# A change to a kernel

A Trainium2 kernel in raw Bass for eight cores. Each change is traced through the code before it is run; then its result is given, and at the end why.

## The inputs

From the reference program:

~~~python
D_MODEL = 1024
BATCH = 8
SEQ = 2048
DEPTH = 2
DEC_BATCH = 128
DEC_SEQ = 4
PAST_LEN = 16384
PAGE_SIZE = 128
N_MIXERS = 2
N_RET_LAYERS = (DEPTH + 1) // 2
N_SWA_LAYERS = DEPTH // 2
RET_HEADS = 4
RET_DK = 256
RET_DV = 512
RET_CHUNK = 128
SWA_Q_HEADS = 16
SWA_KV_HEADS = 4
SWA_GROUP = SWA_Q_HEADS // SWA_KV_HEADS
SWA_HEAD_DIM = 64
WINDOW = 128
SWA_BLOCK = 128
ROPE_THETA = 10000.0
D_FF = -(-8 * D_MODEL // (3 * 256)) * 256
EPS = 1e-6
kernel_name = "retnet_swa_sink_hybrid_step"
F32 = jnp.float32
def setup_inputs(seed: int = 0) -> dict:
    key = jax.random.key(seed)
    ks = jax.random.split(key, 16)
    nrm = lambda k, shape, scale: jax.random.normal(k, shape, F32) * scale
    ret_in_w = 2 * RET_HEADS * RET_DK + 2 * RET_HEADS * RET_DV
    swa_in_w = (SWA_Q_HEADS + 2 * SWA_KV_HEADS) * SWA_HEAD_DIM
    buf = min(WINDOW, PAST_LEN)
    return {
        "x_prompt": nrm(ks[0], (BATCH, SEQ, D_MODEL), 1.0),
        "x_sample": nrm(ks[1], (DEC_BATCH, DEC_SEQ, D_MODEL), 1.0),
        "state_ret": nrm(ks[2], (N_RET_LAYERS, DEC_BATCH, RET_HEADS, RET_DK, RET_DV), 0.3),
        "cache_swa_k": nrm(ks[3], (N_SWA_LAYERS, DEC_BATCH, buf, SWA_KV_HEADS, SWA_HEAD_DIM), 1.0),
        "cache_swa_v": nrm(ks[4], (N_SWA_LAYERS, DEC_BATCH, buf, SWA_KV_HEADS, SWA_HEAD_DIM), 1.0),
        "norm_mix": 1.0 + nrm(ks[5], (DEPTH, D_MODEL), 0.02),
        "norm_ffn": 1.0 + nrm(ks[6], (DEPTH, D_MODEL), 0.02),
        "w_ret_in": nrm(ks[7], (N_RET_LAYERS, D_MODEL, ret_in_w), D_MODEL ** -0.5),
        "w_ret_out": nrm(ks[8], (N_RET_LAYERS, RET_HEADS * RET_DV, D_MODEL), (RET_HEADS * RET_DV) ** -0.5),
        "w_swa_in": nrm(ks[9], (N_SWA_LAYERS, D_MODEL, swa_in_w), D_MODEL ** -0.5),
        "w_swa_out": nrm(ks[10], (N_SWA_LAYERS, SWA_Q_HEADS * SWA_HEAD_DIM, D_MODEL), (SWA_Q_HEADS * SWA_HEAD_DIM) ** -0.5),
        "swa_q_norm": 1.0 + nrm(ks[11], (N_SWA_LAYERS, SWA_HEAD_DIM), 0.02),
        "swa_k_norm": 1.0 + nrm(ks[12], (N_SWA_LAYERS, SWA_HEAD_DIM), 0.02),
        "swa_sinks": nrm(ks[13], (N_SWA_LAYERS, SWA_Q_HEADS), 1.0),
        "w_ffn_in": nrm(ks[14], (DEPTH, D_MODEL, 2 * D_FF), D_MODEL ** -0.5),
        "w_ffn_out": nrm(ks[15], (DEPTH, D_FF, D_MODEL), D_FF ** -0.5),
    }
~~~

## The kernel

This version passes the check below. Parts that the changes do not touch are left out, as marked.

~~~python
from contextlib import ExitStack
import itertools
import numpy as np
import concourse.bass as bass
import concourse.mybir as mybir
from concourse.bass_utils import run_bass_kernel_spmd
F32 = mybir.dt.float32
BF16 = mybir.dt.bfloat16
AF = mybir.ActivationFunctionType
ALU = mybir.AluOpType
AX = mybir.AxisListType
ENGS = ("pe", "act", "dve", "pool", "sp")
D = 1024
SEQ = 2048
NT = 16
NS = 64
NB = 16
TS = 4
PAST = 16384
RH, RDK, RDV = 4, 256, 512
QH, KVH, HD = 16, 4, 64
DFF = 2816
NU = DFF // 128
EPS = 1e-6
TOKS = SEQ + NS
LOOK = {"pe": 48, "act": 32, "dve": 32, "pool": 24, "sp": 24}
WINDOW = {"pe": 4000, "act": 4000, "dve": 4000, "pool": 4000, "sp": 1500}
LAT = {"pe": 0.28, "act": 0.12, "dve": 0.12, "pool": 0.15, "sp": 0.1}
SAME = {"pe": 0.0, "act": 0.06, "dve": 0.06, "pool": 0.1, "sp": 0.0}
# ... lines 30 to 35 stand in the diff
                 "know", "prio", "nbytes")
    def __init__(self, eng, emit):
        self.eng = eng
        self.emit = emit
        self.deps = []
# ... lines 41 to 43 left out
        self.slot = None
# ... lines 45 to 50 left out
        self.tbl = None
# ... lines 52 to 60 left out
        self.vid = vid
# ... lines 62 to 71 left out
        self.vb = vb
        self.fn = fn
        self.shape = fn(0).shape
# ... lines 75 to 77 left out
    def rearrange(self, pat, **kw):
        f = self.fn
        return PV(self.vb, lambda b: f(b).rearrange(pat, **kw))
    def unsqueeze(self, d):
        f = self.fn
        return PV(self.vb, lambda b: f(b).unsqueeze(d))
    def broadcast_to(self, shp):
        f = self.fn
        return PV(self.vb, lambda b: f(b).broadcast_to(shp))
# ... lines 87 to 90 left out
class Prog:
# ... lines 92 to 95 left out
        self.readers = {}
# ... lines 97 to 103 left out
        self.region = 0
        self.bias = 0
# ... lines 106 to 130 left out
    def _track(self, op, reads, writes):
        deps = op.deps
        for k in reads:
            self._first_touch(k, deps)
            w = self.last_w.get(k)
            if w is not None:
                deps.append(w)
            self.readers.setdefault(k, []).append(op)
        for k in writes:
            self._first_touch(k, deps)
            w = self.last_w.get(k)
            if w is not None:
                deps.append(w)
            rs = self.readers.get(k)
            if rs:
# ... lines 146 to 148 left out
    def op(self, eng, emit, reads=(), writes=(), after=(), dur=0.3, tbl=None):
        o = Op(eng, emit)
        o.dur = dur
        o.tbl = tbl
# ... lines 153 to 166 left out
    def dma(self, eng, out, in_, slot, reads=(), writes=(), new_gen=True, after=(), **kw):
        def emit(e, out=out, in_=in_, kw=kw):
            return e.dma_start(out=out, in_=in_, **kw)
        o = Op(eng, emit)
        o.is_dma = True
        self.nseq += 1
        o.seq = self.nseq
        o.prio = self.nseq + self.bias
        nb = 4
        for d_ in out.shape:
            nb *= d_
        o.nbytes = nb
        o.idx = len(self.ops[eng])
        self.ops[eng].append(o)
        o.deps.extend(after)
        c = self.slot_cnt.get(slot, 0)
        if new_gen:
            o.pre_slot_wait = c
        o.slot = slot
        o.cnt = c + 1
        self.slot_cnt[slot] = c + 1
        self._track(o, reads, writes)
        return o
# ... lines 190 to 216 left out
    def schedule(self):
# ... lines 218 to 223 left out
        for o in sorted(allops, key=lambda x: x.seq):
# ... lines 225 to 234 left out
            for d in ds.values():
                succ[id(d)].append((o, o.is_dma and d.is_dma and d in extra and d not in o.deps and o.pre_slot_wait == 0))
# ... lines 237 to 258 left out
        place = {v.vid: i for i, v in enumerate(vbs)}
        oldest = [0]
# ... lines 261 to 275 left out
        def decide(e):
# ... lines 277 to 282 left out
            held = 1 << 60
            for v in pins:
                if v.phys is None:
                    held = v.vid
# ... lines 287 to 289 left out
            for p, sq, i in few:
# ... lines 291 to 293 left out
                r = ready[i]
                if e == "pe" and o.reg and any(regs[g] for g in regs if g < o.reg):
                    continue
# ... lines 297 to 303 stand in the diff
                        if mk not in slot_memo:
                            slot_memo[mk] = bank_slot(*mk)
                        t, b = slot_memo[mk]
                        if t is None:
# ... lines 308 to 312 left out
                st = max(now, r)
# ... lines 314 to 323 left out
        while done < total:
# ... lines 325 to 333 left out
            if pick is None:
                left = {e: len(cand[e]) for e in ENGS}
                print("oldest", oldest[0], vbs[oldest[0]].n)
                dn = set(id(x) for e2 in ENGS for x in order[e2])
# ... lines 338 to 401 left out
    def build(self, resched=True):
# ... lines 403 to 409 left out
        while moved:
            moved = False
            for e in ENGS:
                ops = self.ops[e]
                kn = known[e]
                while ptr[e] < len(ops):
# ... lines 416 to 439 left out
                    for k, v in sorted(need.items(), key=lambda kv: -(via[kv[0]].seq if kv[0] in via else 0)):
# ... lines 441 to 443 left out
                        o.waits.append((k, v))
# ... lines 445 to 526 left out
    tt = np.tile(np.arange(TS, dtype=np.float32), NB)
# ... lines 528 to 565 left out
class Builder:
    swa_blocks = NT
    dbg = frozenset()
# ... lines 569 to 573 left out
        self.P = Prog(nc)
        self.din = {}
        self.dout = {}
# ... lines 577 to 581 left out
        self.dout[name] = self.nc.dram_tensor(name, list(shape), F32, kind="ExternalOutput").ap()
# ... lines 583 to 589 left out
    def alloc(self, name, free_shape, dtype, at=None):
        esz = 2 if dtype == BF16 else 4
        n = int(np.prod(free_shape))
        size = (n * esz + 63) // 64 * 64
        if at is None:
            off = self._find(size)
        else:
            off = at
        assert off + size <= self.R_total, ("SBUF overflow", name, off, size, self.R_total)
        for (o2, s2) in self.live.values():
            assert off + size <= o2 or o2 + s2 <= off, ("overlap live", name)
        self.live[name] = (off, size)
        self.peak = max(getattr(self, "peak", 0), off + size)
        inh = []
        for (o2, s2, n2) in self.freed:
            if not (off + size <= o2 or o2 + s2 <= off):
                inh.extend(self.P.all_ops_of(n2))
        if inh:
            self.P.inherit[name] = inh
        assert name not in self.P.keys_of, ("buffer name reused", name)
        v = self.R[:, off // 4:(off + size) // 4]
        if dtype == BF16:
            v = v.bitcast(BF16)
        v = v[:, 0:n]
        if len(free_shape) == 2:
            v = v.rearrange("p (a b) -> p a b", a=free_shape[0])
        elif len(free_shape) == 3:
            v = v.rearrange("p (a b c) -> p a b c", a=free_shape[0], b=free_shape[1])
        elif len(free_shape) == 4:
            v = v.rearrange("p (a b c d) -> p a b c d", a=free_shape[0], b=free_shape[1], c=free_shape[2])
        return v
# ... lines 621 to 628 left out
    def free(self, *names):
        for name in names:
            off, size = self.live.pop(name)
            self.freed.append((off, size, name))
    @staticmethod
    def _fsz(ap):
        n = 1
        for d_ in ap.shape[1:]:
            n *= d_
        return n
    def mm(self, out, lhsT, rhs, start, stop, reads, writes):
        return self.P.op("pe", lambda e: e.matmul(real(out), lhsT=lhsT, rhs=rhs, start=start, stop=stop), reads, writes,
                         dur=max(0.029, self._fsz(out) * 0.000422))
    def tr(self, out, in_, ident, reads, writes):
        return self.P.op("pe", lambda e: e.transpose(out=real(out), in_=in_, identity=ident), reads, writes, dur=0.06)
    _TBL = {"Silu": "silu", "Sqrt": "sqrt", "Exp": "exp", "Ln": "exp"}
    def act(self, out, in_, func, reads, writes, **kw):
        tbl = self._TBL.get(getattr(func, "name", str(func)).split(".")[-1])
# ... lines 647 to 653 stand in the diff
        if op1 is None:
            return self.P.op(eng, lambda e: e.tensor_scalar(out=out, in0=real(in0), scalar1=s1, scalar2=None, op0=op0), reads, writes,
                             dur=self._vd(out, eng))
        return self.P.op(eng, lambda e: e.tensor_scalar(out=out, in0=real(in0), scalar1=s1, scalar2=s2, op0=op0, op1=op1), reads, writes,
                         dur=self._vd(out, eng))
    def stt(self, out, in0, scalar, in1, op0, op1, reads, writes, eng="dve"):
        return self.P.op(eng, lambda e: e.scalar_tensor_tensor(out=out, in0=real(in0), scalar=scalar, in1=real(in1), op0=op0, op1=op1), reads, writes,
                         dur=self._vd(out, eng))
    def cp(self, out, in_, reads, writes, eng="dve"):
        return self.P.op(eng, lambda e: e.tensor_copy(out=out, in_=real(in_)), reads, writes, dur=self._vd(out, eng))
    def recip(self, out, in_, reads, writes):
        return self.P.op("dve", lambda e: e.reciprocal(out=out, in_=real(in_)), reads, writes, dur=self._vd(out, "dve"))
    def memset(self, ap, val, writes, eng="dve"):
        return self.P.op(eng, lambda e: e.memset(ap, val), (), writes, dur=0.1 + self._fsz(ap) / 2000.0)
    def reduce(self, out, in_, op, reads, writes):
        return self.P.op("dve", lambda e: e.tensor_reduce(out=out, in_=in_, axis=AX.X, op=op), reads, writes,
                         dur=0.12 + self._fsz(in_) / 900.0)
    def init_psum(self):
        self.PS = self.P.psum("PS", [128, 8, 512], F32)
    def bank(self, n=1, pin=False):
        vid = len(self.P.vb_of)
        vb = VBank(vid, n, pin)
        self.P.vb_of[vid] = vb
        return (vb, 0), [("ps", vid, j) for j in range(n)]
    def psf(self, i, n=1):
        vb, j = i
        PS = self.PS
        return PV(vb, lambda b: PS[:, b + j:b + j + n, :].rearrange("p a b -> p (a b)"))
    def psb(self, i):
        vb, j = i
# ... lines 684 to 689 stand in the diff
    def plan_weights(self):
        d = self.din
# ... lines 692 to 697 left out
        only = self.only
# ... lines 699 to 726 left out
        for i, (name, shp, src) in enumerate(pieces):
# ... lines 728 to 742 left out
    def resolve_evictions(self):
        for op, name in self.evictions:
            key = ("W", name)
            w = self.P.last_w.get(key)
            rs = self.P.readers.get(key, [])
# ... lines 748 to 751 left out
    def norm_setup(self):
        P = self.P
        self.gainT = self.alloc("gainT", [4, 8], F32)
        srcs = [("norm_mix", 0), ("norm_ffn", 0), ("norm_mix", 1), ("norm_ffn", 1)]
        for i, (nm, l) in enumerate(srcs):
            P.dma("sp", self.gainT[:, i, :], self.din[nm][l:l + 1, :].rearrange("o (c p) -> p (o c)", p=128), slot="gT",
                  writes=["gainT"], new_gen=False, allow_slow_non_contiguous=True)
        self.hbs = [self.alloc(f"hb{i}", [D], BF16) for i in range(2)]
# ... lines 760 to 766 stand in the diff
            self.norm_cnt += 1
            self.norm_ctx[t] = i
            hb, hk = self.hbs[i], f"hb{i}"
            st = self.nst[:, i, :]
# ... lines 771 to 784 stand in the diff
            bi, bk = self.bank()
            pb = self.psb(bi).rearrange("p (a b) -> p a b", a=8)
            for c in range(8):
                self.tr(pb[:, c, 0:n], hb[0:n, c * 128:(c + 1) * 128], self.ident[0:n, 0:n], [hk, "ident"], bk)
            self.tt(self.HT[:, :, t * 128:t * 128 + n], pb[:, :, 0:n], self.gainT[:, gi, :].unsqueeze(2).broadcast_to([128, 8, n]), ALU.mult,
                    bk + ["gainT"], [("HT", t)])
    def retention(self, next_norm):
        P = self.P
# ... lines 793 to 795 left out
        A = self.alloc
# ... lines 797 to 805 left out
        ta = A("ta", [512], F32); tb = A("tb", [512], F32)
# ... lines 807 to 809 left out
        gated = A("gated", [512], BF16); oTg = A("oTg", [4, 128], BF16)
# ... lines 811 to 821 left out
        HT, X, ident = self.HT, self.X, self.ident
# ... lines 823 to 825 left out
        def rope(ps_i, keys, n, tok0, out, outkey, scale):
            x1 = self.psf(ps_i)[:, 0:n]; x2 = self.psf((ps_i[0], ps_i[1] + 1))[:, 0:n]
            cs = rcos[:, tok0:tok0 + n]; sn = rsin[:, tok0:tok0 + n]
# ... lines 829 to 835 left out
        def proj_fm(wname, n, tok0, htkeys):
            bi, bk = self.bank(2)
# ... lines 838 to 843 left out
        def proj_tm(wname, n, tok0, htkeys):
            bi, bk = self.bank(1)
            w = self.W[wname]
            for dc in range(8):
                self.mm(self.psf(bi)[0:n, :], HT[:, dc, tok0:tok0 + n], w[:, dc, :], dc == 0, dc == 7,
                        [self.wkey[wname]] + htkeys, bk)
            return bi, bk
        def gn_elem(n, o_bank, o_keys, sgbuf, sgkey):
# ... lines 852 to 860 stand in the diff
            ti, tk = self.bank()
            pb = self.psb(ti).rearrange("p (a b) -> p a b", a=8)
            for ec in range(4):
                self.tr(pb[:, ec, 0:n], gated[0:n, ec * 128:(ec + 1) * 128], ident[0:n, 0:n], ["gated", "ident"], tk)
            self.act(oTg[:, :, 0:n], pb[:, 0:4, 0:n], AF.Copy, tk, ["oTg"])
        def gn_out(h, n, xt):
            yi, yk = self.bank(2)
# ... lines 868 to 880 left out
        for h in range(RH):
# ... lines 882 to 889 left out
            bi, bk = proj_fm(f"rq{h}", NS, SEQ, st_keys)
            rope(bi, bk, NS, SEQ, qr_s, "qr_s", 1.0)
            bi, bk = proj_fm(f"rk{h}", NS, SEQ, st_keys)
# ... lines 893 to 1002 left out
            gn_out(h, NS, NT)
        self.free("rcos", "rsin", "decT", "qrow", "kcol", "sdec", "rowmask", "qr0", "qr1", "kr0", "kr1", "qd0", "qd1", "ta", "tb",
                  "vc0", "vc1", "sg4", "sTm0", "sTm1", "ktok0", "ktok1", "gated", "oTg", "Sf", "Sb", "rst", "qr_s", "kr_s", "qd_s",
                  "v_s", "sg_s", "ktok_s", "sTm_s", "qpad0", "qpad1", "kpad0", "kpad1", "S0_0", "S0_1", "S0b")
# ... lines 1007 to 1015 stand in the diff
        uidx = 0
        for gi, G in enumerate(FFN_GROUPS):
            wg, wu, wo = self.W[f"fg{l}_{gi}"], self.W[f"fu{l}_{gi}"], self.W[f"fo{l}_{gi}"]
            kg, ku, ko = self.wkey[f"fg{l}_{gi}"], self.wkey[f"fu{l}_{gi}"], self.wkey[f"fo{l}_{gi}"]
            for si, (tok0, n, htk) in enumerate(tiles):
                ab = aT[si % 2]; abk = f"aT{t}{si % 2}"
# ... lines 1022 to 1036 left out
                for tt_ in range((n + 127) // 128):
                    m = min(128, n - tt_ * 128)
                    xt = (tok0 // 128 + tt_) if tok0 < SEQ else NT
                    yi, yk = self.bank(2)
# ... lines 1041 to 1048 left out
                    if last and gi == ng - 1:
                        if xt < NT:
                            P.dma("sp", self.dout["yp"][xt * 128:(xt + 1) * 128, :], xv, slot="yo", reads=[("X", xt)], new_gen=False)
                        else:
# ... lines 1053 to 1073 stand in the diff
                for g_ in range(2):
                    hd = 4 * hk_ + 2 * g_ + hf
                    col = hk_ * 4 + hf * 2 + g_
# ... lines 1077 to 1152 stand in the diff
            def vdst(ps, bk):
                self.act(vb[:, :, 0:64], ps[:, 256:512].rearrange("p (a b) -> p a b", a=4), AF.Copy, bk, [vbk])
                if n_ == NT - 1:
# ... lines 1156 to 1261 stand in the diff
        P.dma("sp", vs_out[:, 0:124, :], cv[:, 4:128, :], slot="vso")
        self.free("vf", "vaug0", "vaug1", "vaug2", "qT0", "qT1", "kTd0", "kTd1", "kTd2", "pT0", "pT1", "o_n", "oT", "dn")
        vfs = A("vfs", [256], F32); vdn = A("vdn", [4, 2, 64], BF16)
        qT_s = A("qT_s", [8, NS], BF16); kTd_s = A("kTd_s", [4, NS], BF16)
        pn = A("pn", [16, NS], BF16)
# ... lines 1267 to 1291 stand in the diff
            for hk_ in range(4):
                self.mm(self.psf((si[0], si[1] + hf))[0:NS, hk_ * 128:(hk_ + 1) * 128], kTd_s[hf * 64:(hf + 1) * 64, hk_, :],
                        qT_s[hf * 64:(hf + 1) * 64, 2 * hk_:2 * hk_ + 2, :], True, True, ["kTd_s", "qT_s"], [sk_[hf]])
        for hk_ in range(4):
# ... lines 1296 to 1307 left out
        for hk_ in range(4):
# ... lines 1309 to 1315 left out
        for b in range(NB):
# ... lines 1317 to 1336 left out
            for hf in range(2):
                self.act(pc4[:, :, hf, :], self.psf((si[0], si[1] + hf))[:, 0:32].rearrange("p (k x) -> p k x", k=4), AF.Exp, [sk_[hf]], [pck],
                         scale=HD ** -0.5)
# ... lines 1340 to 1347 left out
        for hk_ in range(4):
# ... lines 1349 to 1353 left out
        for hk_ in range(4):
# ... lines 1355 to 1359 left out
        for hf2 in range(2):
            yi, yk = self.bank(2)
            for hf in range(2):
                idx = 0
                for hk_ in range(4):
                    for g_ in range(2):
                        cch = 2 * hk_ + g_
                        lh = o_sn[hf * 64:(hf + 1) * 64, hk_ * 4 + hf * 2 + g_, :]
                        self.mm(self.psf((yi[0], yi[1] + hf))[0:NS, :], lh, wso[hf * 64:(hf + 1) * 64, cch, hf2 * 512:(hf2 + 1) * 512],
                                idx == 0, idx == 7, ["o_sn", kso], [yk[hf]])
                        idx += 1
            xh = xv[:, hf2 * 512:(hf2 + 1) * 512]
# ... lines 1372 to 1379 stand in the diff
        P = self.P
        inp, outp = self.inp, self.outp
        inp("xp", [SEQ, D]); inp("xs", [NS, D]); inp("state", [NB, RH, RDK, RDV]); inp("ck", [NB, 128, 256]); inp("cv", [NB, 128, 256])
        inp("norm_mix", [2, D]); inp("norm_ffn", [2, D])
# ... lines 1384 to 1390 left out
        st = self.stage
        if isinstance(st, (set, frozenset, tuple, list)):
            self.only = set(st)
        else:
            self.only = set(["ret", "ffn0", "swa", "ffn1"][:min(int(st), 4)])
        self.init_mem(R_F32)
        self.init_psum()
        self.X = self.alloc("Xbuf", [NT + 1, D], F32)
# ... lines 1399 to 1406 stand in the diff
        self.nmask = self.alloc("nmask", [NS], BF16)
        self.rcos = self.alloc("rcos", [TOKS], BF16)
        self.rsin = self.alloc("rsin", [TOKS], BF16)
# ... lines 1410 to 1417 left out
        for t in range(NT):
            xl.append(P.dma("sp", self.X[:, t, :], self.din["xp"][t * 128:(t + 1) * 128, :], slot=("x", t), writes=[("X", t)],
                            after=([xl[t - 4]] if t >= 4 else [])))
# ... lines 1421 to 1427 stand in the diff
        else:
            self.free("rcos", "rsin")
            for t in allt:
                self.norm_tile(1, t)
# ... lines 1432 to 1436 left out
        if "ffn0" in only:
            self.ffn(0, last=False, next_norm=nn(2))
        else:
# ... lines 1440 to 1447 stand in the diff
        if "ffn1" in only:
            self.ffn(1, last=True)
# ... lines 1450 to 1483 left out
    rs = res.results
# ... lines 1485 to 1493 left out
~~~

## The check

Each version is built for the chip and then run in the instruction-level simulator with its race detector on. The run must end, and the outputs must be finite and agree with the reference within bounds. A version can fail by a data race, a semaphore race, a deadlock, NaN or inf, wrong values, a read of memory that it has not written, or a refusal by the build. The simulator fills memory that was never written with NaN and refuses most reads of bytes that still belong to an earlier tile.

## Change 1, to the kernel above

~~~diff
--- before.py
+++ after.py
@@ -30,6 +30,7 @@
 TBL_PEN = 120
 EPS_T = 0.05
 RESERVE = 2
+AHEAD = 12
 DMA_RATE = 190e3
 class Op:
     __slots__ = ("eng", "emit", "deps", "idx", "sig", "sigcnt", "slot", "cnt", "is_dma", "waits", "pre_slot_wait", "seq", "dur", "tbl", "reg", "vbs", "fin",
@@ -297,7 +298,7 @@
                 bad = False
                 for vb in o.vbs:
                     if vb.phys is None:
-                        if vb.vid > held:
+                        if vb.vid > held or place.get(vb.vid, 0) > oldest[0] + AHEAD:
                             bad = True
                             break
                         mk = (vb.n, place.get(vb.vid, -1) == oldest[0])
@@ -647,7 +648,7 @@
         return self.P.op("act", lambda e: e.activation(out=real(out), in_=real(in_), func=func, **kw), reads, writes,
                          dur=(0.38 if "accum_out" in kw else 0.19) + self._fsz(out) * 0.000833, tbl=tbl)
     def _vd(self, out, eng):
-        return 0.2 + self._fsz(out) * 0.0022 if eng == "pool" else 0.15 + self._fsz(out) * 0.00104
+        return 0.25 + self._fsz(out) * 0.0022 if eng == "pool" else 0.15 + self._fsz(out) * 0.00104
     def tt(self, out, in0, in1, op, reads, writes, eng="dve"):
         return self.P.op(eng, lambda e: e.tensor_tensor(out=out, in0=real(in0), in1=real(in1), op=op), reads, writes, dur=self._vd(out, eng))
     def ts(self, out, in0, s1, s2, op0, op1, reads, writes, eng="dve"):
@@ -684,6 +685,7 @@
         PS = self.PS
         return PV(vb, lambda b: PS[:, b + j, :].bitcast(BF16))
 W_ELEMS = 24576
+MASK_POOL = (1, 3)
 FFN_GROUPS = [4, 4, 4, 4, 3, 3]
 R_F32 = 53150
 class Mega(Builder):
@@ -760,7 +762,10 @@
         self.nst = self.alloc("nst", [2, 4], F32)
         self.norm_cnt = 0
         self.norm_ctx = {}
-    def norm_tile(self, gi, t, part="ab", lnexp=False):
+    def rsq(self, out, in_, n, keys):
+        self.ts(in_, in_, EPS, None, ALU.add, None, keys, keys, eng="pool")
+        self.tt(out, in_, self.mhalf[0:n, :].broadcast_to(list(in_.shape)), ALU.pow, keys + ["mhalf"], keys, eng="pool")
+    def norm_tile(self, gi, t, part="ab"):
         n = 128 if t < NT else NS
         if "a" in part:
             i = self.norm_cnt % 2
@@ -771,14 +776,9 @@
             sk = ("nst", i)
             xk = ("X", t)
             x = self.X[0:n, t, :]
-            self.act(hb[0:n, :], x, AF.Square, [xk], [hk, sk], accum_out=st[0:n, 0:1])
-            if lnexp:
-                self.act(st[0:n, 1:2], st[0:n, 0:1], AF.Ln, [sk, "epsb"], [sk], scale=1.0 / D, bias=self.epsb[0:n, 0:1])
-                self.act(st[0:n, 2:3], st[0:n, 1:2], AF.Exp, [sk], [sk], scale=-0.5)
-            else:
-                self.act(st[0:n, 1:2], st[0:n, 0:1], AF.Sqrt, [sk, "epsb"], [sk], scale=1.0 / D, bias=self.epsb[0:n, 0:1])
-                self.recip(st[0:n, 2:3], st[0:n, 1:2], [sk], [sk])
-            self.ts(hb[0:n, :], x, st[0:n, 2:3], None, ALU.mult, None, [xk, sk], [hk])
+            self.act(hb[0:n, :], x, AF.Square, [xk], [hk, sk], scale=D ** -0.5, accum_out=st[0:n, 0:1])
+            self.rsq(st[0:n, 1:2], st[0:n, 0:1], n, [sk])
+            self.act(hb[0:n, :], x, AF.Copy, [xk, sk], [hk], scale=st[0:n, 1:2])
         if "b" in part:
             i = self.norm_ctx.pop(t)
             hb, hk = self.hbs[i], f"hb{i}"
@@ -852,9 +852,8 @@
             i = gcnt[0] % 2
             gcnt[0] += 1
             r_ = rst[:, i, :]; rk = ("rst", i)
-            self.act(gated[0:n, :], self.psf(o_bank)[0:n, :], AF.Square, o_keys, ["gated", rk], accum_out=r_[0:n, 0:1])
-            self.act(r_[0:n, 1:2], r_[0:n, 0:1], AF.Sqrt, [rk, "epsb"], [rk], scale=1.0 / RDV, bias=self.epsb[0:n, 0:1])
-            self.recip(r_[0:n, 2:3], r_[0:n, 1:2], [rk], [rk])
+            self.act(gated[0:n, :], self.psf(o_bank)[0:n, :], AF.Square, o_keys, ["gated", rk], scale=RDV ** -0.5, accum_out=r_[0:n, 0:1])
+            self.rsq(r_[0:n, 2:3], r_[0:n, 0:1], n, [rk])
             self.stt(gated[0:n, :], self.psf(o_bank)[0:n, :], r_[0:n, 2:3], sgbuf[0:n, :], ALU.mult, ALU.mult,
                      o_keys + [rk, sgkey], ["gated"])
         def gn_tr(n):
@@ -1007,9 +1006,11 @@
     def ffn(self, l, last, next_norm=None):
         P = self.P
         A = self.alloc
-        t = f"f{l}"
-        sgl = [A(f"sgl{t}{i}", [512], BF16) for i in range(2)]
-        aT = [A(f"aT{t}{i}", [4, 512], BF16) for i in range(2)]
+        t = ""
+        if l == 0:
+            self.sgl = [A(f"sgl{i}", [512], BF16) for i in range(2)]
+            self.aT = [A(f"aT{i}", [4, 512], BF16) for i in range(2)]
+        sgl, aT = self.sgl, self.aT
         HT, X = self.HT, self.X
         tiles = [(s * 512, 512, [("HT", 4 * s + i) for i in range(4)]) for s in range(4)] + [(SEQ, NS, [("HT", NT)])]
         ng = len(FFN_GROUPS)
@@ -1053,21 +1054,18 @@
                             P.dma("sp", self.dout["ys"][:, :], xv, slot="yo", reads=[("X", xt)], new_gen=False)
                 for xt in pend_norm:
                     next_norm(xt)
-        self.free(*[f"sgl{t}{i}" for i in range(2)], *[f"aT{t}{i}" for i in range(2)])
     def swa_consts(self):
         P = self.P
         A = self.alloc
         c = self.din
         scos = A("scos", [NT + 1, 32], F32); ssin = A("ssin", [NT + 1, 32], F32)
-        gqk = A("gqk", [20, 64], F32)
+        gq = A("gq", [2, 64], F32)
         esink = A("esink", [16], F32); esinkp = A("esinkp", [16], F32)
         ones = A("ones", [128], BF16)
         P.dma("sp", scos, c["c_scos"][:, :, :], slot="c0", writes=["scos"])
         P.dma("sp", ssin, c["c_ssin"][:, :, :], slot="c1", writes=["ssin"])
-        for hh in range(16):
-            P.dma("sp", gqk[:, hh, :], c["swa_q_norm"][0:1, :].partition_broadcast(128), slot="c5", writes=[("gqk", hh)], new_gen=False)
-        for hh in range(4):
-            P.dma("sp", gqk[:, 16 + hh, :], c["swa_k_norm"][0:1, :].partition_broadcast(128), slot="c5", writes=[("gqk", 16 + hh)], new_gen=False)
+        P.dma("sp", gq[:, 0, :], c["swa_q_norm"][0:1, :].partition_broadcast(128), slot="c5", writes=[("gq", 0)])
+        P.dma("sp", gq[:, 1, :], c["swa_k_norm"][0:1, :].partition_broadcast(128), slot="c8", writes=[("gq", 1)])
         P.dma("sp", esink, c["swa_sinks"][0:1, :].partition_broadcast(128), slot="c6", writes=["esink"])
         for hk_ in range(4):
             for hf in range(2):
@@ -1077,76 +1075,75 @@
                     P.dma("sp", esinkp[:, col:col + 1], c["swa_sinks"][0:1, hd:hd + 1].partition_broadcast(128), slot="c7",
                           writes=[("esinkp", col)], new_gen=False)
         self.memset(ones, 1.0, ["ones"])
-        self.swa_c = (scos, ssin, gqk, esink, esinkp, ones)
+        self.swa_c = (scos, ssin, gq, esink, esinkp, ones)
     def swa(self, next_norm):
         P = self.P
         A = self.alloc
         c = self.din
         HT, X, ident = self.HT, self.X, self.ident
-        scos, ssin, gqk, esink, esinkp, ones = self.swa_c
+        scos, ssin, gq, esink, esinkp, ones = self.swa_c
         band, cmask, nmask = self.band, self.cmask, self.nmask
-        gqk_keys = [("gqk", i) for i in range(20)]
         esp_keys = [("esinkp", i) for i in range(16)]
         self.act(esink, esink, AF.Exp, ["esink"], ["esink"])
         self.act(esinkp, esinkp, AF.Exp, esp_keys, ["esinkp"])
-        qk = A("qk", [20, 64], F32); sq = A("sq", [20, 64], BF16); qkr = A("qkr", [20, 64], F32)
-        ta = A("sta", [20, 32], F32); tb = A("stb", [20, 32], F32)
-        sst = A("sst", [3, 20], F32)
-        q_r = A("q_r", [16, 64], BF16); kdup = A("kdup", [4, 2, 64], BF16)
+        qa = A("qa", [20, 64], F32); qb_ = A("qb_", [20, 64], F32); sq = A("sq", [20, 64], BF16)
+        tabs = [A(f"tabs{i}", [4, 64], F32) for i in range(2)]
+        sst = A("sst", [2, 2, 20], F32)
+        q_rs = [A(f"q_r{i}", [16, 64], BF16) for i in range(1)]; kdups = [A(f"kdup{i}", [4, 2, 64], BF16) for i in range(2)]
+        kf = A("kf", [256], F32)
         vf = A("vf", [256], F32)
         vaug = [A(f"vaug{i}", [4, 65], BF16) for i in range(3)]
         qTs = [A(f"qT{i}", [8, 128], BF16) for i in range(2)]
         kTd = [A(f"kTd{i}", [4, 128], BF16) for i in range(3)]
-        pT = [A(f"pT{i}", [2, 512], BF16) for i in range(2)]
+        pT = [A(f"pT{i}", [2, 4, 128], BF16) for i in range(2)]
         o_n = A("o_n", [16, 64], BF16); oT = A("oT", [8, 128], BF16)
-        dn = A("dn", [2, 4], F32)
+        dn = A("dn", [2, 2, 8], F32)
         for i in range(3):
             self.memset(vaug[i][:, :, 64:65], 1.0, [f"vaug{i}"])
         wsi = [self.W[f"si{j}"] for j in range(3)]
         ksi = [self.wkey[f"si{j}"] for j in range(3)]
         wso, kso = self.W["so"], self.wkey["so"]
-        def front_proj(n, tok0, htk):
+        fcnt = [0]
+        def front(n, tok0, htk, tbl, vdst_ops, kf32):
+            i2 = fcnt[0] % 2
+            fcnt[0] += 1
+            tb_ = tabs[i2]; tbk = f"tabs{i2}"
+            q_r, qrk = q_rs[0], "q_r0"
+            kd, kdk = kdups[i2], f"kdup{i2}"
+            for w in range(2):
+                for j, src in enumerate((scos, ssin)):
+                    self.tt(tb_[0:n, 2 * w + j, :].rearrange("p (a b) -> p a b", a=2), gq[0:n, w, :].rearrange("p (a b) -> p a b", a=2),
+                            src[0:n, tbl, :].unsqueeze(1).broadcast_to([n, 2, 32]), ALU.mult,
+                            [("gq", w), "scos" if j == 0 else "ssin"], [(tbk, 2 * w + j)], eng="pool")
+            b1, bk1 = self.bank(1)
+            for dc in range(8):
+                self.mm(self.psf(b1)[0:n, :], HT[:, dc, tok0:tok0 + n], wsi[2][:, dc, :], dc == 0, dc == 7, [ksi[2]] + htk, bk1)
             b2, bk2 = self.bank(2)
-            b1, bk1 = self.bank(1)
-            bi = [b2, (b2[0], 1), b1]
-            bk = bk2 + bk1
-            for j in range(3):
+            for j in range(2):
                 for dc in range(8):
-                    self.mm(self.psf(bi[j])[0:n, :], HT[:, dc, tok0:tok0 + n], wsi[j][:, dc, :], dc == 0, dc == 7, [ksi[j]] + htk, [bk[j]])
-            return bi, bk
-        def front_parts(n, tbl, bi, bk, vdst_ops):
-            psq = self.psf(bi[0], 2)
-            ps = self.psf(bi[2], 1)
-            qkf = qk.rearrange("p a b -> p (a b)")
-            sqf = sq.rearrange("p a b -> p (a b)")
-            x1 = qk[0:n, :, 0:32]; x2 = qk[0:n, :, 32:64]
-            cs = scos[0:n, tbl, :].unsqueeze(1).broadcast_to([n, 20, 32]); sn = ssin[0:n, tbl, :].unsqueeze(1).broadcast_to([n, 20, 32])
-            def p0():
-                self.act(qkf[0:n, 0:1024], psq[0:n, :], AF.Copy, bk[0:2], ["qk"])
-                self.act(qkf[0:n, 1024:1280], ps[0:n, 0:256], AF.Copy, bk[2:3], ["qk"])
-                vdst_ops(ps, bk[2:3])
-                self.act(sqf[0:n, :], qkf[0:n, :], AF.Square, ["qk"], ["sq"])
-            def p1():
-                self.reduce(sst[0:n, 0, :], sq[0:n], ALU.add, ["sq"], [("sst", 0)])
-                self.act(sst[0:n, 1, :], sst[0:n, 0, :], AF.Ln, [("sst", 0), "epsb"], [("sst", 1)], scale=1.0 / HD, bias=self.epsb[0:n, 0:1])
-                self.act(sst[0:n, 2, :], sst[0:n, 1, :], AF.Exp, [("sst", 1)], [("sst", 2)], scale=-0.5)
-                self.tt(qk[0:n], qk[0:n], sst[0:n, 2, :].unsqueeze(2).broadcast_to([n, 20, 64]), ALU.mult, ["qk", ("sst", 2)], ["qk"])
-                self.tt(qk[0:n], qk[0:n], gqk[0:n], ALU.mult, ["qk"] + gqk_keys, ["qk"])
-            def p2():
-                self.tt(ta[0:n], x1, cs, ALU.mult, ["qk", "scos"], ["sta"])
-                self.tt(tb[0:n], x2, sn, ALU.mult, ["qk", "ssin"], ["stb"])
-                self.tt(qkr[0:n, :, 0:32], ta[0:n], tb[0:n], ALU.subtract, ["sta", "stb"], ["qkr"])
-            def p3():
-                self.tt(ta[0:n], x2, cs, ALU.mult, ["qk", "scos"], ["sta"])
-                self.tt(tb[0:n], x1, sn, ALU.mult, ["qk", "ssin"], ["stb"])
-                self.tt(qkr[0:n, :, 32:64], ta[0:n], tb[0:n], ALU.add, ["sta", "stb"], ["qkr"])
-                self.act(q_r[0:n], qkr[0:n, 0:16, :], AF.Copy, ["qkr"], ["q_r"])
-                self.act(kdup[0:n], qkr[0:n, 16:20, :].unsqueeze(2).broadcast_to([n, 4, 2, 64]), AF.Copy, ["qkr"], ["kdup"])
-            return [p0, p1, p2, p3]
-        def qkv_front(n, tok0, htk, tbl, vdst_ops):
-            bi, bk = front_proj(n, tok0, htk)
-            for p in front_parts(n, tbl, bi, bk, vdst_ops):
-                p()
+                    self.mm(self.psf((b2[0], j))[0:n, :], HT[:, dc, tok0:tok0 + n], wsi[j][:, dc, :], dc == 0, dc == 7, [ksi[j]] + htk, [bk2[j]])
+            pk = self.psf(b1)[0:n, 0:256].rearrange("p (a b) -> p a b", a=4)
+            pq = self.psf(b2, 2)[0:n, :].rearrange("p (a b) -> p a b", a=16)
+            ss, sk = sst[0:n, i2, 0, :], ("sst", i2)
+            rs = sst[0:n, i2, 1, :]
+            self.act(sq[0:n, 16:20, :], pk, AF.Square, bk1, [("sq", 1)], scale=HD ** -0.5)
+            self.act(sq[0:n, 0:16, :], pq, AF.Square, bk2, [("sq", 0)], scale=HD ** -0.5)
+            vdst_ops(self.psf(b1), bk1)
+            for buf, bkey, j in ((qa, "qa", 0), (qb_, "qb_", 1)):
+                self.tt(buf[0:n, 16:20, :], pk, tb_[0:n, 2 + j, :].unsqueeze(1).broadcast_to([n, 4, 64]), ALU.mult, bk1 + [(tbk, 2 + j)], [(bkey, 1)])
+                self.tt(buf[0:n, 0:16, :], pq, tb_[0:n, j, :].unsqueeze(1).broadcast_to([n, 16, 64]), ALU.mult, bk2 + [(tbk, j)], [(bkey, 0)])
+            self.reduce(ss, sq[0:n], ALU.add, [("sq", 0), ("sq", 1)], [sk])
+            self.rsq(rs, ss, n, [sk])
+            al = [("qa", 0), ("qa", 1)]; bl = [("qb_", 0), ("qb_", 1)]
+            self.tt(qa[0:n, :, 0:32], qa[0:n, :, 0:32], qb_[0:n, :, 32:64], ALU.subtract, al + bl, al, eng="pool")
+            self.tt(qa[0:n, :, 32:64], qa[0:n, :, 32:64], qb_[0:n, :, 0:32], ALU.add, al + bl, al, eng="pool")
+            self.tt(kd[0:n], qa[0:n, 16:20, :].unsqueeze(2).broadcast_to([n, 4, 2, 64]),
+                    rs[:, 16:20].unsqueeze(2).unsqueeze(3).broadcast_to([n, 4, 2, 64]), ALU.mult, [("qa", 1), sk], [kdk])
+            self.tt(q_r[0:n], qa[0:n, 0:16, :], rs[:, 0:16].unsqueeze(2).broadcast_to([n, 16, 64]), ALU.mult, [("qa", 0), sk], [qrk])
+            if kf32:
+                self.tt(kf[0:n].rearrange("p (a b) -> p a b", a=4), qa[0:n, 16:20, :], rs[:, 16:20].unsqueeze(2).broadcast_to([n, 4, 64]),
+                        ALU.mult, [("qa", 1), sk], ["kf"])
+            return q_r, qrk, kd, kdk
         nblk = self.swa_blocks
         def mk_vdst(n_):
             vb = vaug[n_ % 3]; vbk = f"vaug{n_ % 3}"
@@ -1156,106 +1153,97 @@
                     self.act(vf, ps[:, 256:512], AF.Copy, bk, ["vf"])
                     P.dma("sp", self.dout["vp"][:, :], vf, slot="vpo", reads=["vf"])
             return vdst
-        def front_tr(n_):
+        def front_tr(n_, fr):
+            q_r, qrk, kd, kdk = fr
             qT = qTs[n_ % 2]; qTk = f"qT{n_ % 2}"
             ktb = kTd[n_ % 3]; ktk = f"kTd{n_ % 3}"
             if n_ == NT - 1:
-                P.dma("sp", self.dout["kp"][:, :], qkr[:, 16:20, :].rearrange("p a b -> p (a b)"), slot="kpo", reads=["qkr"])
+                P.dma("sp", self.dout["kp"][:, :], kf, slot="kpo", reads=["kf"])
+            ti, tk = self.bank()
+            pb = self.psb(ti).rearrange("p (a b) -> p a b", a=8)
+            for hk_ in range(4):
+                self.tr(pb[:, hk_, :], kd[:, hk_, :, :].rearrange("p a b -> p (a b)"), ident, [kdk, "ident"], tk)
+            self.act(ktb, pb[:, 0:4, :], AF.Copy, tk, [ktk])
             ti, tk = self.bank()
             pb = self.psb(ti).rearrange("p (a b) -> p a b", a=8)
             for cc in range(8):
-                self.tr(pb[:, cc, :], q_r[:, 2 * cc:2 * cc + 2, :].rearrange("p a b -> p (a b)"), ident, ["q_r", "ident"], tk)
+                self.tr(pb[:, cc, :], q_r[:, 2 * cc:2 * cc + 2, :].rearrange("p a b -> p (a b)"), ident, [qrk, "ident"], tk)
             self.act(qT, pb, AF.Copy, tk, [qTk])
-            ti, tk = self.bank()
-            pb = self.psb(ti).rearrange("p (a b) -> p a b", a=8)
-            for hk_ in range(4):
-                self.tr(pb[:, hk_, :], kdup[:, hk_, :, :].rearrange("p a b -> p (a b)"), ident, ["kdup", "ident"], tk)
-            self.act(ktb, pb[:, 0:4, :], AF.Copy, tk, [ktk])
         def scores(n_, hk_):
             qT = qTs[n_ % 2]; qTk = f"qT{n_ % 2}"
             kbs = ([n_ - 1] if n_ > 0 else []) + [n_]
             nkb = len(kbs)
+            m0 = 0 if n_ > 0 else 1
             pt = pT[hk_ % 2]; ptk = f"pT{hk_ % 2}"
             si, sk_ = self.bank(2)
             w_ = nkb * 256
             for kbi, kb_ in enumerate(kbs):
                 for hf in range(2):
-                    self.mm(self.psf((si[0], si[1] + hf))[:, kbi * 256:(kbi + 1) * 256],
+                    self.mm(self.psf((si[0], hf))[:, kbi * 256:(kbi + 1) * 256],
                             kTd[kb_ % 3][hf * 64:(hf + 1) * 64, hk_, :], qT[hf * 64:(hf + 1) * 64, 2 * hk_:2 * hk_ + 2, :],
                             True, True, [f"kTd{kb_ % 3}", qTk], [sk_[hf]])
-            m0 = 0 if n_ > 0 else 1
-            for hf in range(2):
-                self.act(pt[:, hf, 0:w_], self.psf((si[0], si[1] + hf))[:, 0:w_], AF.Exp, [sk_[hf]], [ptk], scale=HD ** -0.5)
-                pv4 = pt[:, hf, 0:w_].rearrange("p (k g q) -> p k g q", g=2, q=128)
-                self.tt(pv4, pv4, band[:, m0:m0 + nkb, :].unsqueeze(2).broadcast_to([128, nkb, 2, 128]), ALU.mult, [ptk, "band"], [ptk])
-        def pvnorm(n_, hk_):
+            src = self.psf(si, 2).rearrange("p (h x) -> p h x", h=2)[:, :, 0:w_].rearrange("p h (k x) -> p h k x", k=nkb)
+            dst = pt[:, m0:2, :, :].rearrange("p k (h g) q -> p h k (g q)", h=2)
+            self.act(dst, src, AF.Exp, sk_, [ptk], scale=HD ** -0.5)
+            pv3 = pt[:, m0:2, :, :]
+            self.tt(pv3, pv3, band[:, m0:2, :].unsqueeze(2).broadcast_to([128, nkb, 4, 128]), ALU.mult, [ptk, "band"], [ptk],
+                    eng="pool" if hk_ in MASK_POOL else "dve")
+        pvb = [None]
+        def pvmm(n_, hk_):
             kbs = ([n_ - 1] if n_ > 0 else []) + [n_]
             nkb = len(kbs)
+            m0 = 0 if n_ > 0 else 1
             pt = pT[hk_ % 2]; ptk = f"pT{hk_ % 2}"
-            pvi, pvk = self.bank()
-            pv = self.psf(pvi)[:, 0:260].rearrange("p (a b) -> p a b", a=4)
+            if hk_ % 2 == 0:
+                pvb[0] = self.bank(2)
+            pvi, pvk = pvb[0]
+            pv = self.psf((pvi[0], hk_ % 2))[:, 0:260].rearrange("p (a b) -> p a b", a=4)
             for j in range(4):
                 hf, g_ = j % 2, j // 2
                 for kbi, kb_ in enumerate(kbs):
-                    self.mm(pv[:, j, :], pt[:, hf, kbi * 256 + g_ * 128:kbi * 256 + g_ * 128 + 128], vaug[kb_ % 3][:, hk_, :],
-                            kbi == 0, kbi == nkb - 1, [ptk, f"vaug{kb_ % 3}"], pvk)
-            self.tt(dn[:, 0, :], pv[:, :, 64], esink[:, 4 * hk_:4 * hk_ + 4], ALU.add, pvk + ["esink"], [("dn", 0)])
-            self.recip(dn[:, 1, :], dn[:, 0, :], [("dn", 0)], [("dn", 1)])
-            self.tt(o_n[:, 4 * hk_:4 * hk_ + 4, :], pv[:, :, 0:64], dn[:, 1, :].unsqueeze(2).broadcast_to([128, 4, 64]), ALU.mult,
-                    pvk + [("dn", 1)], ["o_n"])
+                    self.mm(pv[:, j, :], pt[:, m0 + kbi, hf * 2 + g_, :], vaug[kb_ % 3][:, hk_, :],
+                            kbi == 0, kbi == nkb - 1, [ptk, f"vaug{kb_ % 3}"], [pvk[hk_ % 2]])
+            if hk_ % 2 == 1:
+                pr = hk_ // 2
+                pv2 = self.psf(pvi, 2).rearrange("p (b x) -> p b x", b=2)[:, :, 0:260].rearrange("p b (a c) -> p b a c", a=4)
+                d0 = dn[:, 0, pr * 4:pr * 4 + 8] if False else dn[:, pr, 0, :]
+                d1 = dn[:, pr, 1, :]
+                self.tt(d0.rearrange("p (b a) -> p b a", b=2), pv2[:, :, :, 64], esink[:, 8 * pr:8 * pr + 8].rearrange("p (b a) -> p b a", b=2),
+                        ALU.add, pvk + ["esink"], [("dn", pr)])
+                self.recip(d1, d0, [("dn", pr)], [("dn", pr)])
+                self.tt(o_n[:, 8 * pr:8 * pr + 8, :].rearrange("p (b a) d -> p b a d", b=2), pv2[:, :, :, 0:64],
+                        d1.rearrange("p (b a) -> p b a", b=2).unsqueeze(3).broadcast_to([128, 2, 4, 64]), ALU.mult,
+                        pvk + [("dn", pr)], [("o_n", pr)])
         def o_tr(n_):
             ti, tk = self.bank()
             pb = self.psb(ti).rearrange("p (a b) -> p a b", a=8)
             for cc in range(8):
-                self.tr(pb[:, cc, :], o_n[:, 2 * cc:2 * cc + 2, :].rearrange("p a b -> p (a b)"), ident, ["o_n", "ident"], tk)
+                self.tr(pb[:, cc, :], o_n[:, 2 * cc:2 * cc + 2, :].rearrange("p a b -> p (a b)"), ident, [("o_n", cc // 4), "ident"], tk)
             self.act(oT, pb, AF.Copy, tk, ["oT"])
         def o_mm(n_):
             yi, yk = self.bank(2)
             for hf in range(2):
                 for cc in range(8):
-                    self.mm(self.psf((yi[0], yi[1] + hf)), oT[:, cc, :], wso[:, cc, hf * 512:(hf + 1) * 512], cc == 0, cc == 7, ["oT", kso], [yk[hf]])
+                    self.mm(self.psf((yi[0], hf)), oT[:, cc, :], wso[:, cc, hf * 512:(hf + 1) * 512], cc == 0, cc == 7, ["oT", kso], [yk[hf]])
             xv = X[:, n_, :]
             self.tt(xv, xv, self.psf(yi, 2), ALU.add, [("X", n_)] + yk, [("X", n_)])
             next_norm(n_, "a")
-        if nblk > 0:
-            bi, bk = front_proj(128, 0, [("HT", 0)])
-            for p in front_parts(128, 0, bi, bk, mk_vdst(0)):
-                p()
-            front_tr(0)
-        for n_ in range(nblk + 1):
-            cur = n_ < nblk
-            nxt = n_ + 1 < nblk
-            prv = n_ - 1 if n_ > 0 else None
-            parts = None
-            if cur:
-                scores(n_, 0)
-            if prv is not None:
-                o_tr(prv)
-            for hk_ in range(4):
-                if cur:
-                    if hk_ + 1 < 4:
-                        scores(n_, hk_ + 1)
-                    pvnorm(n_, hk_)
-                if hk_ == 0 and nxt:
-                    bi, bk = front_proj(128, (n_ + 1) * 128, [("HT", n_ + 1)])
-                    parts = front_parts(128, n_ + 1, bi, bk, mk_vdst(n_ + 1))
-                    parts[0]()
-                if hk_ == 1 and prv is not None:
-                    o_mm(prv)
-                if hk_ == 1 and nxt:
-                    parts[1]()
-                if hk_ == 2 and nxt:
-                    parts[2]()
-                if hk_ == 2 and prv is not None:
-                    next_norm(prv, "b")
-                if hk_ == 3 and nxt:
-                    parts[3]()
-            if nxt:
-                front_tr(n_ + 1)
-        if "nosample" in self.dbg:
-            self.free("scos", "ssin", "gqk", "esink", "esinkp", "ones", "qk", "sq", "qkr", "sta", "stb", "sst", "q_r", "kdup",
-                      "vf", "vaug0", "vaug1", "vaug2", "qT0", "qT1", "kTd0", "kTd1", "kTd2", "pT0", "pT1", "o_n", "oT", "dn")
-            return
+        for n_ in range(nblk):
+            if n_ == 0:
+                front_tr(0, front(128, 0, [("HT", 0)], 0, mk_vdst(0), False))
+            fr = None
+            for pr in range(2):
+                scores(n_, 2 * pr)
+                scores(n_, 2 * pr + 1)
+                if pr == 0 and n_ + 1 < nblk:
+                    fr = front(128, (n_ + 1) * 128, [("HT", n_ + 1)], n_ + 1, mk_vdst(n_ + 1), n_ + 1 == NT - 1)
+                pvmm(n_, 2 * pr)
+                pvmm(n_, 2 * pr + 1)
+            if fr is not None:
+                front_tr(n_ + 1, fr)
+            o_tr(n_)
+            o_mm(n_)
+            next_norm(n_, "b")
         ck, cv = c["ck"], c["cv"]
         ks_out, vs_out = self.dout["ks"], self.dout["vs"]
         P.dma("sp", ks_out[:, 0:124, :], ck[:, 4:128, :], slot="kso")
@@ -1267,25 +1255,25 @@
         kc = [A(f"kc{i}", [256], F32) for i in range(2)]; vcc = [A(f"vcc{i}", [256], F32) for i in range(2)]
         kcd = A("kcd", [4, 2, 64], BF16); vcd = [A(f"vcd{i}", [4, 2, 64], BF16) for i in range(2)]
         kTc = A("kTc", [4, 128], BF16); pc = [A(f"pc{i}", [16, TS], BF16) for i in range(2)]
-        dsb = A("dsb", [16, NS], F32); o_sn = A("o_sn", [16, NS], BF16)
         def vdst_s(ps, bk):
             self.act(vfs[0:NS, :], ps[0:NS, 256:512], AF.Copy, bk, ["vfs"])
             self.act(vdn[0:NS], ps[0:NS, 256:512].rearrange("p (a b) -> p a b", a=4).unsqueeze(2).broadcast_to([NS, 4, 2, 64]), AF.Copy,
                      bk, ["vdn"])
-        qkv_front(NS, SEQ, [("HT", NT)], NT, vdst_s)
+        q_r, qrk, kdup, kdk = front(NS, SEQ, [("HT", NT)], NT, vdst_s, True)
+        self.free("qa", "qb_", "sq", "tabs0", "tabs1", "sst")
+        dsb = A("dsb", [16, NS], F32); o_sn = A("o_sn", [16, NS], BF16)
         for b in range(NB):
-            P.dma("sp", ks_out[b, 124:128, :], qkr[4 * b:4 * b + 4, 16:20, :].rearrange("p a b -> p (a b)"), slot="kso2", reads=["qkr"],
-                  new_gen=False)
+            P.dma("sp", ks_out[b, 124:128, :], kf[4 * b:4 * b + 4, :], slot="kso2", reads=["kf"], new_gen=False)
             P.dma("sp", vs_out[b, 124:128, :], vfs[4 * b:4 * b + 4, :], slot="vso2", reads=["vfs"], new_gen=False)
         ti, tk = self.bank()
         pb = self.psb(ti).rearrange("p (a b) -> p a b", a=8)
         for cc in range(8):
-            self.tr(pb[:, cc, 0:NS], q_r[0:NS, 2 * cc:2 * cc + 2, :].rearrange("p a b -> p (a b)"), ident[0:NS, 0:NS], ["q_r", "ident"], tk)
+            self.tr(pb[:, cc, 0:NS], q_r[0:NS, 2 * cc:2 * cc + 2, :].rearrange("p a b -> p (a b)"), ident[0:NS, 0:NS], [qrk, "ident"], tk)
         self.act(qT_s, pb[:, :, 0:NS], AF.Copy, tk, ["qT_s"])
         ti, tk = self.bank()
         pb = self.psb(ti).rearrange("p (a b) -> p a b", a=8)
         for hk_ in range(4):
-            self.tr(pb[:, hk_, 0:NS], kdup[0:NS, hk_, :, :].rearrange("p a b -> p (a b)"), ident[0:NS, 0:NS], ["kdup", "ident"], tk)
+            self.tr(pb[:, hk_, 0:NS], kdup[0:NS, hk_, :, :].rearrange("p a b -> p (a b)"), ident[0:NS, 0:NS], [kdk, "ident"], tk)
         self.act(kTd_s, pb[:, 0:4, 0:NS], AF.Copy, tk, ["kTd_s"])
         si, sk_ = self.bank(2)
         for hf in range(2):
@@ -1372,8 +1360,8 @@
             for hf in range(2):
                 self.tt(xh, xh, self.psf((yi[0], yi[1] + hf))[0:NS, :], ALU.add, [("X", NT), yk[hf]], [("X", NT)])
         next_norm(NT)
-        self.free("scos", "ssin", "gqk", "esink", "esinkp", "ones", "qk", "sq", "qkr", "sta", "stb", "sst",
-                  "q_r", "kdup",
+        self.free("scos", "ssin", "gq", "esink", "esinkp", "ones",
+                  "q_r0", "kdup0", "kdup1", "kf",
                   "vfs", "vdn", "qT_s", "kTd_s", "pn", "kc0", "kc1", "vcc0", "vcc1", "kcd", "vcd0", "vcd1", "kTc", "pc0", "pc1",
                   "dsb", "o_sn")
     def build(self, consts):
@@ -1399,8 +1387,8 @@
         self.HT = self.alloc("HTbuf", [8, TOKS], BF16)
         self.WA = self.alloc("WAbuf", [W_ELEMS], BF16)
         self.ident = self.alloc("ident", [128], BF16)
-        self.epsb = self.alloc("epsb", [1], F32)
-        self.memset(self.epsb, EPS, ["epsb"])
+        self.mhalf = self.alloc("mhalf", [1], F32)
+        self.memset(self.mhalf, -0.5, ["mhalf"])
         P.dma("pool", self.ident, self.din["c_ident"][:, :], slot="cid", writes=["ident"])
         self.band = self.alloc("band", [2, 128], BF16)
         self.cmask = self.alloc("cmask", [TS], BF16)
@@ -1421,7 +1409,7 @@
         self.plan_weights()
         only = self.only
         self.norm_setup()
-        nn = lambda gi, le=False: (lambda t, part="ab": self.norm_tile(gi, t, part, lnexp=le))
+        nn = lambda gi, le=False: (lambda t, part="ab": self.norm_tile(gi, t, part))
         allt = list(range(NT)) + [NT]
         if "ret" in only:
             self.retention(nn(1))
@@ -1440,8 +1428,7 @@
             for t in allt:
                 self.norm_tile(2, t)
         if "swa" in only:
-            self.swa(nn(3, True))
-            self.P.region = 1
+            self.swa(nn(3))
         else:
             for t in allt:
                 self.norm_tile(3, t)
~~~

### Trace

1. Hunks in order.
- `AHEAD = 12` and the scheduler test `place.get(vb.vid, 0) > oldest[0] + AHEAD`: restricts which virtual PSUM banks may be placed.
- `_vd`: the pool duration estimate only.
- `MASK_POOL`: which score masks run on pool.
- `rsq`, `norm_tile`, `gn_elem`: Sqrt/Ln/Exp/reciprocal become pool add and pow; buffers nst, rst, hb, gated, mhalf.
- `ffn`: sgl and aT are allocated once and never freed.
- `swa_consts`: gqk becomes gq [2,64], slots c5 and c8.
- `swa`: new buffers and `front`; merged two-bank scores; paired PV; new loop; kf; frees moved.
- `build`: mhalf replaces epsb; `region = 1` is gone.

2. Can AHEAD stall the scheduler? The oldest unplaced virtual bank that is not pinned has place equal to `oldest[0]`, and `oldest[0] > oldest[0] + 12` is false, so its operations are never barred by the new term. Banks barred at distance 13 become admissible as the oldest advances. The printed `mk` flag treats the oldest specially. The body of `bank_slot` is left out, so the proof that a slot is always reserved cannot be completed from print. The new term only reduces the number of young holders. The region test begins `e == "pe" and o.reg`; with region staying 0 it never fires.

3. Are the swa bank demands schedulable? Trip n: scores take 2 + 2 banks, front takes 1 and 2, PV takes 2, transposes take 1 each. That is 9 if all were live at once. `scores(n,0)` releases its pair after the Exp, which needs only pT0. PV pair 0 needs pT0, pT1 and its own pair; it does not need the front. Front banks are released by ACT squares, the V copy and DVE multiplies, whose WAR partners, among them the previous front's readers of qa, are all earlier in the program. No dependency points from an older bank's release to a younger bank, so oldest-first placement resolves it.

4. Is rsq right and legal? Square with `scale=D ** -0.5` sums x²/D, so `accum_out` is the mean. Pool adds EPS in place, then raises to `mhalf`, set by `self.memset(self.mhalf, -0.5, ["mhalf"])`. All operands are SBUF; a pool PSUM operand would be illegal, and there is none. Shapes are [n,1] or [n,20], and mhalf [n,1] broadcasts to each. The Trainium skill does not say whether pool has pow. The key chain `keys + ["mhalf"]` orders ACT, then pool, then consumer. Pool reads only partitions its own core wrote, so the cross-core staleness described in the Trainium skill's GPSIMD reference does not arise between the two.

5. hb and gated: Square writes hb, then `AF.Copy` with `scale=st[0:n, 1:2]` rewrites it, reading sk. In gn, `rsq(r_[0:n, 2:3], r_[0:n, 0:1]...)` feeds `r_[0:n, 2:3]` in the stt. Column 2 is written before it is read.

6. FFN names: with `t = ""` the key `f"aT{t}{si % 2}"` gives aT0 and aT1, matching the allocations. The second call takes `self.sgl` and `self.aT`, so no name is reused.

7. Space is near the limit, so bytes are added. Region: 53150·4 = 212600. X 69632, HT 33792, WA 49152, ident 256, mhalf 64, band 512, cmask 64, nmask 128, gainT 128, hb 4096, nst 64: 157888. scos and ssin 4352, gq 512, esinks 128, ones 256: 163136. sgl 2048 and aT 8192: 173376. swa: qa 5120, qb_ 5120, sq 2560, tabs 2048, sst 320, q_r 2048, kdup 2048, kf 1024, vf 1024, vaug 1728, qT 4096, kTd 3072, pT 4096, o_n 2048, oT 2048, dn 128: 38528. Total 211904, leaving 696 bytes.

8. Fragmentation then matters. rcos and rsin leave a hole of 8448 below gainT. Assuming `_find` (left out) is first fit: with ffn0 allocated first, sgl0, sgl1 and aT0 take 6144, scos 2176, the two esinks 128, remainder 0. With swa_consts first: 5248, sgl 2048, tabs0 1024, dn 128, remainder 0. Both orders fill the hole exactly. Allocations in left-out lines remain unknown.

9. Sample phase: 173376 + 20288 for the front buffers and kf + 14080 for vfs through pc gives 207744. qa, qb_, sq, tabs and sst are freed only after `front(NS, ...)`, then dsb 4096 and o_sn 2048 fit qa's and qb_'s space, with `inherit` ordering them behind old users. The final free names only live buffers: q_r0, kdup0, kdup1 and kf are still live.

10. front arithmetic: tabs index 2w+j: 0,1 are q cos,sin; 2,3 are k. qa = x·g·cos, qb_ = x·g·sin. Pool forms qa[0:32] − qb_[32:64] and qa[32:64] + qb_[0:32]; the second reads qa's upper half, untouched by the first. The factor rs commutes with rotation. kd is [n,4,2,64] with rs as [n,4,1,1] broadcast. This is correct for n = 128 and 64.

11. Scores, trip 0: m0 = 1, nkb = 1, w_ = 256; source [128,2,1,256], destination `pt[:, 1:2]` [128,2,1,256], PV reads `pt[:, 1 + 0, ...]`. The unwritten k=0 half is not read. Trips 1 and 15: m0 = 0, nkb = 2, source [128,2,2,256]; columns kbi·256 + g·128 + q map to pt[k, 2hf+g, q], which is what PV reads as `hf * 2 + g_`. Band 0:2 follows k.

12. PV: two banks, one per hk parity. Each group starts and ends before the next in its bank, so a later start clears bits only of closed groups. esink 8pr + 4b + j equals the old 4hk + j. `("o_n", cc // 4)`: chunks 0–3 are heads 0–7, pr 0.

13. Rings: front(n+1) and front_tr(n+1) write vaug and kTd at (n+1)%3 in the trip that reads n−1 and n; these are distinct. kf is written at n+1 = 15 and again by the sample; the kp DMA reads under key kf, so the rewrite waits.

14. Do two engines touch one PSUM bank unordered? ACT squares read pk and pq, and DVE multiplies read the same banks. `_track` adds no edge for a read after a read. The Trainium skill's PSUM page says ACT and DVE reads of one bank and quadrant at once raise a collision on silicon. Both are reads, so no value depends on order in memory terms. Whether the simulator's detector counts read pairs is not shown, so this stays open as the main hazard. The passing code's gn_elem orders its ACT and DVE reads through rst; the new front has no such chain between square and multiply.

15. gq DMAs: keys ("gq",0) and ("gq",1) on separate slots, each read under its own key.

16. Weighing: no arithmetic, naming, space or ordering fault is established. The riskiest access is the ACT/DVE read pair of step 14. No line orders it; what limits it is that neither access writes, while every write is ordered by the bank keys `bk1` and `bk2`. Next come pool pow and the 696-byte margin. The forecast is a pass, with a bank conflict report as the chief alternative.

Verdict before the run: it passes the check (chance of passing: 71 in 100).

### Result

The version failed with a data race.

~~~text
PsumBankConflict: PSUM bank conflict (core 0): DVE READ(PS) and the earlier Activation READ(PS) both use PSUM bank 0, partitions 0-31, and nothing orders them: the earlier instruction is Activation instruction #678 and engine DVE is only synchronized with Activation instructions through #676.
Prior Instruction I-13875 : ACT Activation out=[dt.bfloat16@R_set+93408:[[106300, 128], [1, 256]]] in=[dt.float32@PS_set:[[4096, 128], [1, 256]], 0, 0.125, 0] func=ActivationFunctionType.Square 
Current Instruction I-16905 : DVE TensorTensor out=[dt.float32@R_set+44656:[[53150, 128], [1, 256]]] in=[dt.float32@PS_set:[[4096, 128], [1, 256]], dt.float32@R_set+40352:[[53150, 128], [0, 4], [1, 64]]] op=AluOpType.mult 
~~~

## Trying a fix

Step 14 found it: the earlier Activation Square (scale 0.125, 256 columns, hence `pk`) and the current DVE multiply into `qa` both read bank 0, and no key joins them. The V copies that `vdst_ops` issues on `bk1`, and `pq` on `bk2`, have the same gap; each multiply must follow all ACT readers of its bank.

~~~diff
--- before.py
+++ after.py
@@ -1129,8 +1129,10 @@
             self.act(sq[0:n, 16:20, :], pk, AF.Square, bk1, [("sq", 1)], scale=HD ** -0.5)
             self.act(sq[0:n, 0:16, :], pq, AF.Square, bk2, [("sq", 0)], scale=HD ** -0.5)
-            vdst_ops(self.psf(b1), bk1)
+            vks = vdst_ops(self.psf(b1), bk1)
             for buf, bkey, j in ((qa, "qa", 0), (qb_, "qb_", 1)):
-                self.tt(buf[0:n, 16:20, :], pk, tb_[0:n, 2 + j, :].unsqueeze(1).broadcast_to([n, 4, 64]), ALU.mult, bk1 + [(tbk, 2 + j)], [(bkey, 1)])
-                self.tt(buf[0:n, 0:16, :], pq, tb_[0:n, j, :].unsqueeze(1).broadcast_to([n, 16, 64]), ALU.mult, bk2 + [(tbk, j)], [(bkey, 0)])
+                self.tt(buf[0:n, 16:20, :], pk, tb_[0:n, 2 + j, :].unsqueeze(1).broadcast_to([n, 4, 64]), ALU.mult,
+                        bk1 + [(tbk, 2 + j), ("sq", 1)] + vks, [(bkey, 1)])
+                self.tt(buf[0:n, 0:16, :], pq, tb_[0:n, j, :].unsqueeze(1).broadcast_to([n, 16, 64]), ALU.mult,
+                        bk2 + [(tbk, j), ("sq", 0)], [(bkey, 0)])
             self.reduce(ss, sq[0:n], ALU.add, [("sq", 0), ("sq", 1)], [sk])
             self.rsq(rs, ss, n, [sk])
@@ -1153,4 +1155,6 @@
                     self.act(vf, ps[:, 256:512], AF.Copy, bk, ["vf"])
                     P.dma("sp", self.dout["vp"][:, :], vf, slot="vpo", reads=["vf"])
+                    return [vbk, "vf"]
+                return [vbk]
             return vdst
         def front_tr(n_, fr):
@@ -1260,4 +1264,5 @@
             self.act(vdn[0:NS], ps[0:NS, 256:512].rearrange("p (a b) -> p a b", a=4).unsqueeze(2).broadcast_to([NS, 4, 2, 64]), AF.Copy,
                      bk, ["vdn"])
+            return ["vfs", "vdn"]
         q_r, qrk, kdup, kdk = front(NS, SEQ, [("HT", NT)], NT, vdst_s, True)
         self.free("qa", "qb_", "sq", "tabs0", "tabs1", "sst")
~~~

Reading `("sq", 1)` and the keys returned by `vdst_ops` makes each `pk` multiply follow every ACT read of its bank; `("sq", 0)` does so for `pq`. All new edges point backward in program order, so they close no cycle, and no buffer grows. The other changed bank users, scores, PV, transposes and `o_mm`, read through one engine. What remains is a wrong value or a race in later code that the first stop hid. Chance of passing: 80 in 100.

The patched version passed the check.

The run confirms that the added read keys order every multiply in `front` after the ACT reads of its bank; the patched version was not run on a chip. The fault is cured, and ACT and DVE reads no longer overlap on those banks. The same keys also make later writers of `sq` and `vaug` wait for the multiplies. The forecast's "read through one engine" passes over `gn_elem`, which reads one bank through ACT and DVE, chained by `rk`.

## Why change 1 failed

The deciding rule is in the PSUM page that step 14 cites, and the message reports a breach of it: two engines on one bank and quadrant at once collide, reads against reads included. For a key that an operation reads, `_track` appends `last_w`, here the matmul, and no earlier reader. The body of `_first_touch` is left out, but the message shows that nothing else ordered this pair.

Before the change only ACT read the projection banks in swa, by Copy into `qk` and by the copies in `vdst_ops`, so no two engines read one of those banks.

The page measured ScalarE-read with VectorE-read raising `PSUM_COLLISION`, with colliding readers mostly getting wrong data, so a chip run whose reads overlap would be harmed. This kernel was not run there.

The trace in hindsight. Step 14 found the very pair and the missing edge. That the detector's treatment of read pairs was not shown is true, but the page it cites already makes such a pair a fault. Its false sentence is "Both are reads, so no value depends on order in memory terms": that page reports wrong data. Step 16 repeated it with "what limits it is that neither access writes", and its claim that no ordering fault is established is false, because step 14 had established one. The two calls in `front`, the read loop of `_track` and the page's rule were ground enough to forecast a failure before the run.

Step 14 also says that `gn_elem` is ordered through rst, which is right: Square writes `rk`, and the stt needs it after Sqrt and the reciprocal in the passing code, and after `rsq` in the changed lines.

The sentence "No dependency points from an older bank's release to a younger bank" in step 3 was asserted, not fully shown, and that step's total of 9 banks leaves out the transposes that it lists and the pair of `o_mm`. The pool `pow` and the space margin, left as risks, also stand in the patched version, which passes; its edits touch neither.

To carry over. When a change lets two engines use the same 32-partition quadrant of a PSUM bank, look for a chain of dependencies that orders them, even if both only read; a tracker that orders a read only against the last writer leaves two readers free to collide.
